# A change to a kernel

A Trainium2 kernel in raw Bass. Each change is traced through the code before it is run; then its result is given, and at the end why.

## The inputs

From the reference program:

~~~python
D_MODEL = 1024
BATCH = 1
SEQ = 256
DEPTH = 2
MEM_LEN = 256
ROPE_THETA = 500000.0
ROPE_FRAC = 4
LN_EPS = 1e-5
NEG_INF = -1e30
DEEPNORM_ALPHA = (2 * DEPTH) ** 0.25
DEEPNORM_BETA = (8 * DEPTH) ** -0.25
A_HEADS = 4
A_QK_DIM = D_MODEL // 32
A_V_DIM = 2 * A_QK_DIM
A_QBLK = 128
B_HEADS = 6
B_HEAD_DIM = D_MODEL // 16
B_GROUPS = ((128, 1), (512, 4), (2048, 16))
C_HEADS = 4
C_K_DIM = 3 * D_MODEL // 64
C_V_DIM = 3 * D_MODEL // 32
C_GATE_RANK = 16
C_GATE_TAU = 16.0
C_CHUNK = 16
IN_SPLITS = (
    A_HEADS * 2 * A_QK_DIM, A_HEADS * 2 * A_QK_DIM, A_HEADS * A_V_DIM,
    B_HEADS * B_HEAD_DIM, B_HEADS * B_HEAD_DIM, B_HEADS * B_HEAD_DIM,
    C_HEADS * C_K_DIM, C_HEADS * C_K_DIM, C_HEADS * C_V_DIM, C_HEADS * C_V_DIM,
    C_GATE_RANK,
)
IN_BOUNDS = tuple(int(c) for c in np.cumsum((0,) + IN_SPLITS))
IN_COLS = IN_BOUNDS[-1]
VALUE_SLOTS = (2, 5, 8)
XA_HEADS = 4
XA_HEAD_DIM = D_MODEL // XA_HEADS
N_EXPERTS = 8
TOP_K = 2
F_MOE = 7 * D_MODEL // 2
~~~

The reference program's inputs, by name, type and shape:

~~~text
x: float32 [1, 256, 1024]
mem: float32 [1, 256, 1024]
positions: int32 [1, 256]
w_in: float32 [2, 1024, 3088]
lam_q1: float32 [2, 32]
lam_k1: float32 [2, 32]
lam_q2: float32 [2, 32]
lam_k2: float32 [2, 32]
diff_norm_g: float32 [2, 64]
gla_wa2: float32 [2, 16, 192]
gla_ba: float32 [2, 192]
gla_norm_g: float32 [2, 96]
w_out: float32 [2, 1024, 1024]
ln_mix_g: float32 [2, 1024]
ln_mix_b: float32 [2, 1024]
xa_wq: float32 [2, 1024, 1024]
xa_wkv: float32 [2, 1024, 2048]
xa_wo: float32 [2, 1024, 1024]
ln_xa_g: float32 [2, 1024]
ln_xa_b: float32 [2, 1024]
ffd_w13: float32 [1, 1024, 5632]
ffd_w2: float32 [1, 2816, 1024]
moe_router: float32 [1, 1024, 8]
moe_w13: float32 [1, 8, 1024, 7168]
moe_w2: float32 [1, 8, 3584, 1024]
ln_ffn_g: float32 [2, 1024]
ln_ffn_b: float32 [2, 1024]
~~~

## The kernel

This version passes the check below. Parts that the changes do not touch are left out, as marked.

~~~python
import math
from contextlib import ExitStack
import numpy as np
import concourse.bass as bass
from concourse import mybir
F32 = mybir.dt.float32
I32 = mybir.dt.int32
F32R = mybir.dt.float32r
ALU = mybir.AluOpType
ACT = mybir.ActivationFunctionType
AX = mybir.AxisListType.X
P = 128
D = 1024
S = 256
T = S // P
KC = D // P
N = 512
DEPTH = 2
# ... lines 19 to 22 left out
AH, AQ, AV = 4, 32, 64
BH, BD = 6, 64
CH, CK, CV, CR = 4, 48, 96, 16
TAU = 16.0
XH, XD = 4, 256
A_Q, A_K, A_VAL = 0, 256, 512
B_Q, B_K, B_VAL = 768, 1152, 1536
C_Q, C_K, C_VAL, C_G, C_RANK = 1920, 2112, 2304, 2688, 3072
IN_COLS = 3088
F_DENSE = 2816
NE, F_MOE = 8, 3584
# ... lines 34 to 40 left out
IN_P, KV_P, OUT_P, Q_P, O_P = 6, 4, 2, 2, 2
# ... lines 42 to 49 left out
HALF_AT = {name: i for i, name in enumerate(DENSE_HALVES)}
# ... lines 51 to 56 left out
def high_homes():
    homes = {}
    turn = 0
    for l, n, g in SPLIT_HALVES:
# ... lines 61 to 71 left out
        else:
            stage = (n - IN_P - KV_P) // 2
            at = 2 * ((n - IN_P - KV_P) % 2) + g
# ... lines 75 to 83 left out
UNITS = 7
# ... lines 85 to 89 left out
LEVELS = 7
# ... lines 91 to 93 left out
def shape_constants():
# ... lines 95 to 103 left out
    level = np.zeros((P, LEVELS, P // 2), np.int32)
    for v in range(LEVELS):
        half = (P // 2) >> v
# ... lines 107 to 118 left out
def bass_decoder(nc, a, out):
    ctx = ExitStack()
    with ctx:
        def sb(name, shape, dt=F32):
            return ctx.enter_context(nc.sbuf_tensor(name, shape, dt))
        def sem(name):
            return ctx.enter_context(nc.semaphore(name))
# ... lines 126 to 132 left out
        ident, before, ones, place = (square[:, n, :] for n in range(4))
# ... lines 134 to 191 left out
        o_tok = late[:, 8192:10240].rearrange("p (t d) -> p t d", t=T)
        dec = late[:, 10240:14336].rearrange("p (v n) -> p v n", v=8)
# ... lines 194 to 202 left out
        memT = sb("memT", [P, KC, S])
        centred = memT[:, 0:D // S, :].rearrange("p c s -> p (c s)")
        h = sb("h", [P, T, IN_COLS])
        hflat = h[:, :, :].rearrange("p t n -> p (t n)")
        h_hi = h_r[:, :, :].rearrange("p t n -> p (t n)")[:, 0:F_DENSE // P * S].rearrange("p (c s) -> p c s", s=S)
        h_lo = late_r[:, 2048:2048 + F_DENSE // P * S].rearrange("p (c s) -> p c s", s=S)
        q_tok = h[:, :, 0:D]
        o_xa = h[:, :, D:2 * D]
# ... lines 211 to 217 stand in the diff
                "dec_early": late_r[:, 10240:12288], "keys": late_r[:, 4096:6144], "v_mem": late_r[:, 6144:8192],
                "probs": late_r[:, 14336:16384], "xT": xT_r[:, :, :].rearrange("p c s -> p (c s)")}
        high_split = {"h_qk": h_r[:, :, A_Q:B_VAL].rearrange("p t (s n) -> p s t n", s=2)[:, :, :, 0:N],
                      "h_gate": h_r[:, :, 2 * D:3 * D].rearrange("p t (s n) -> p s t n", s=2)}
        pT = qk[:, 0, :, :].rearrange("p n s -> p (n s)").rearrange("p (c s) -> p c s", c=8)
        memT_lo = sb("memT_lo", [P, KC, S], F32R)[:, :, :]
        mask_a = sb("mask_a", [P, T, S])
        mask_b = sb("mask_b", [P, T, S])
        level = sb("level", [P, LEVELS, P // 2], I32)
        lamv = sb("lamv", [P, DEPTH, 4, AQ])
        g_a = sb("g_a", [P, DEPTH, AV])
        g_c = sb("g_c", [P, DEPTH, CV])
# ... lines 230 to 243 left out
        oa_sq = decay_sum[:, :, :, :].rearrange("p b t s -> p (b t s)").rearrange("p (t n) -> p t n", t=T)
        lamp = sb("lamp", [P, 2, AQ])
        lams = sb("lams", [P, 4])
# ... lines 247 to 249 left out
        ps = ctx.enter_context(nc.psum_tensor("ps", [P, 8, N], F32))
# ... lines 251 to 261 left out
        acc_taken = [sem(f"acc_taken{b}") for b in range(4)]
        tp_ready = [sem(f"tp_ready{b}") for b in range(4)]
# ... lines 264 to 270 stand in the diff
        z_psum, z_abs, z_ln = sem("z_psum"), sem("z_abs"), sem("z_ln")
        angles, trig_ready = sem("angles"), sem("trig_ready")
# ... lines 273 to 278 left out
        gate_silu = sem("gate_silu")
        scores_ready, score_taken = sem("scores_ready"), sem("score_taken")
        max_ready, probs_ready, diff_ready = sem("max_ready"), sem("probs_ready"), sem("diff_ready")
        turn_ready, turn_taken, pv_done = sem("turn_ready"), sem("turn_taken"), sem("pv_done")
        oa_taken, dilated_taken = sem("oa_taken"), sem("dilated_taken")
        dec_diff, dec_exp = sem("dec_diff"), sem("dec_exp")
# ... lines 285 to 291 stand in the diff
        xo_ready, xo_taken = sem("xo_ready"), sem("xo_taken")
        var_ready, rstd_ready = sem("var_ready"), sem("rstd_ready")
# ... lines 294 to 318 left out
        vstep = sem("vstep")
        sstep = sem("sstep")
# ... lines 321 to 327 stand in the diff
                TURN[name, l] = 2 + 6 * l + n
        def acc_use(l, n):
            return l * L1_ACC + (n if n < IN_P else n - KV_P)
        def w_panel(l, n):
            def cols(w, c0, width=N):
                return w.rearrange("(c p) n -> p c n", p=P)[:, :, c0:c0 + width]
            for w, count in ((a["w_in"][l], IN_P), (a["xa_wkv"][l], KV_P), (a["w_out"][l], OUT_P),
# ... lines 335 to 344 left out
        def dense_src(l, n, g):
            src = w_panel(l, n)
# ... lines 347 to 365 left out
        def piece_bank(i):
            return (1, 1, 5, 7, 5, 2, 3, 1)[i]
        def piece_out(i):
            n, t = divmod(i, 2)
            if n < 2:
                return kT[:, 2 * i:2 * i + 2, :].rearrange("p c s -> p (c s)")
            return v_mem[:, t, (n - 2) * N:(n - 1) * N]
# ... lines 373 to 379 left out
        def wait_used(engine, index):
# ... lines 381 to 386 left out
            elif IN_P <= n < IN_P + KV_P:
                engine.wait_ge(kv_psum, 2 * KV_P * l + 2 * (n - IN_P) + 2)
# ... lines 389 to 396 stand in the diff
        @block.sync
        def _(sp):
# ... lines 399 to 401 left out
            sp.dma_start(ident, a["square"][:, 0, :]).then_inc(x_in, 16)
# ... lines 403 to 407 left out
            def load_constants():
# ... lines 409 to 420 left out
                ):
                    sp.dma_start(dst, src).then_inc(const_in, 16)
# ... lines 423 to 425 left out
            def load_ln(k):
# ... lines 427 to 430 left out
                for n, w in enumerate((g, b)):
                    sp.dma_start(ln_gb[:, n, :], a[w][l:l + 1, :].to_broadcast([P, D])).then_inc(ln_in, 16)
            def dense(l, n):
                for g in range(1 if n == L1 - 1 else 2):
                    at = HALF_AT[l, n, g]
                    if at == 0:
                        continue
                    if at >= DENSE_SLOTS:
                        wait_used(sp, at - DENSE_SLOTS)
                    sp.dma_start(raw_half(l, n, g), dense_src(l, n, g)).then_inc(dense_in[at % DENSE_SLOTS], 16)
# ... lines 441 to 460 left out
            def item_half(q, i, e):
                if q < 4 * MOE_PAIRS:
                    c0 = (q // 2 % 2) * F_MOE + q // 4 * N
                    r = 4 * (q % 2)
                    src = a["moe_w13"][0, e].rearrange("(c p) n -> p c n", p=P)[:, r:r + 4, c0:c0 + N]
                else:
                    r = 2 * (q - 4 * MOE_PAIRS)
                    src = a["moe_w2"][0, e].rearrange("(c p) n -> p c n", p=P)[:, r:r + 2, :]
                slot = ring[:, RAW_ORDER[q % RAW_SLOTS], :].rearrange("p (c n) -> p c n", c=4 if q < 4 * MOE_PAIRS else 2)
                sp.dma_start(slot, src).then_inc(raw_in[q % RAW_SLOTS], 16)
# ... lines 471 to 489 left out
            with sp.If(n_items > NE):
                with sp.Fori(NE, n_items) as i:
                    e = sp.value_load(table_i[0:1, bass.ds(i - (NE - 1), 1)], min_val=0, max_val=NE - 1)
                    item_halves(i, e)
            for m, (t, at) in enumerate(((0, slice(0, D)), (1, slice(0, N)), (1, slice(N, D)))):
                sp.wait_ge(ln_done, T * 5 + m + 1)
                sp.dma_start(out[0].rearrange("(t p) d -> p t d", p=P)[:, t, at], acc[:, t, at]).then_inc(out_done, 16)
            sp.wait_ge(out_done, 16 * 3)
        @block.gpsimd
        def _(pool):
            pool.memset(above[:, 0, :, :, :], 1.0).then_inc(warm_set, 1)
            pool.memset(mhalf[:, :], -0.5).then_inc(pstep, 1)
# ... lines 502 to 508 stand in the diff
            for l in range(DEPTH):
                pool.wait_ge(scores_ready, UNITS * l + 1)
                clear(1)
# ... lines 512 to 522 stand in the diff
                    power(POWERS * l + 3 + n, slice(n % T, n % T + 1))
        @block.scalar
        def _(act):
            step = [0]
            def done(ins):
                step[0] += 1
                ins.then_inc(sstep, 1)
                act.wait_ge(sstep, step[0])
            def take(l, n, t, dst, signal):
# ... lines 532 to 534 left out
                act.copy(dst, ps[:, b, :]).then_inc(signal, 1)
                act.wait_ge(signal, signal_count[signal.name] + 1)
                signal_count[signal.name] += 1
                act.sem_inc(acc_taken[b], 1)
# ... lines 539 to 552 left out
            def split_high(count):
                for _ in range(count):
                    k = dense_splits[0]
                    name = SPLIT_HALVES[k]
                    at = HALF_AT[name]
                    act.wait_ge(dense_in[at % DENSE_SLOTS], 16 * (at // DENSE_SLOTS + 1))
                    if HIGH_BEFORE[name]:
                        wait_used(act, HALF_AT[HIGH_BEFORE[name]])
                    act.copy(high_half(*name), as_high(raw_half(*name), *name)).then_inc(dense_hi, 1)
                    dense_splits[0] += 1
            def take_piece(l, i):
                act.wait_ge(kv_psum, 2 * KV_P * l + i + 1)
                act.copy(piece_out(i), ps[:, piece_bank(i), :]).then_inc(kv_act, 1)
# ... lines 566 to 568 left out
            )):
                act.dma_start(dst, src, allow_slow_non_contiguous=(n == 0)).then_inc(pos_in, 16)
            def first_high():
                act.wait_ge(first_in, 16)
                act.copy(high_half(*SPLIT_HALVES[0])[:, 0:2, :], raw_half(*SPLIT_HALVES[0])[:, 0:2, :]).then_inc(first_hi, 1)
            def rest_high():
                act.wait_ge(dense_in[0], 16)
                act.copy(high_half(*SPLIT_HALVES[0])[:, 2:4, :], raw_half(*SPLIT_HALVES[0])[:, 2:4, :]).then_inc(dense_hi, 1)
# ... lines 577 to 581 left out
            def high(q, i, first=False):
# ... lines 583 to 585 left out
                act.copy(w_hi[:, q % SPLIT_SLOTS, :], ring[:, RAW_ORDER[q % RAW_SLOTS], :]).then_inc(hi_ready, 1)
# ... lines 587 to 590 left out
            for l in range(DEPTH):
                for n in range(IN_P):
# ... lines 593 to 606 left out
                    if n == 1:
                        act.wait_ge(rank_in, 16 * (l + 1))
                        act.copy(wr_hi, w_rank[:, l, :, :]).then_inc(wr_high, 1)
                    if n == 2:
                        act.wait_ge(rankT_psum, l + 1)
                        act.copy(rankT, ps[0:CR, 4, 0:S]).then_inc(rankT_sb, 1)
                        act.wait_ge(lam_dots, l + 1)
                        act.activation(lams[:, 0:2], lams[:, 0:2], ACT.Exp).then_inc(lam_exps, 1)
# ... lines 615 to 619 left out
                    if n == 4:
                        split_high(1)
                        act.wait_ge(decT_psum, l + 1)
                        act.copy(tr[:, 14:16, :], ps[:, 6, :].rearrange("p (b s) -> p b s", b=2)).then_inc(decT_sb, 1)
# ... lines 624 to 630 left out
                        act.copy(cpad[:, :, CH:2 * CH, 0:CK],
                                 h[:, :, C_K:C_VAL].rearrange("p t (h k) -> p t h k", h=CH)).then_inc(cqk_ready, 1)
# ... lines 633 to 640 left out
                def exps(u):
                    act.wait_ge(max_ready, UNITS * l + u + 1)
                    for i in range(4):
                        w = P * ((u if u < 4 else i) % 2 + 1)
                        ins = act.activation(s4[:, u % 2, i, 0:w], s4[:, u % 2, i, 0:w], ACT.Exp,
                                             bias=nmax[:, u % 2, i:i + 1], accum_out=sums[:, 4 * u + i:4 * u + i + 1])
                    ins.then_inc(probs_ready, 1)
# ... lines 648 to 653 stand in the diff
                    c0, c1 = (0, 2) if u < 4 and u % 2 == 0 else (2, 6) if u < 4 else (0, 6)
                    if c0 == 0:
                        ins = act.copy(pT[:, 0:2, :], ps[:, 2, 0:2 * P].rearrange("p (c s) -> p c s", c=2))
                        if c1 > 2:
                            done(ins)
# ... lines 659 to 669 stand in the diff
                split_high(1)
                take_piece(l, 5)
# ... lines 672 to 674 left out
                take_piece(l, 6)
                act.wait_ge(level_scores, GSTEPS * (l + 1))
                for hp in range(2):
                    act.copy(stx[:, :, hp, :], ps[:, 4 + 2 * hp, 0:S].rearrange("p (b s) -> p b s", b=2))\
                        .then_inc(cross_taken, 1)
                for t in range(T):
                    act.wait_ge(gla_out, T * l + t + 1)
                    act.activation(gla_sq[:, t, :], ps[:, 2 + t, 0:CH * CV], ACT.Square).then_inc(gla_square, 1)
# ... lines 683 to 689 left out
                def cross_exps(t):
                    act.wait_ge(xmax_ready, T * l + t + 1)
                    for i in range(XH):
                        ins = act.activation(s4[:, t, i, :], cross_bank(t, i), ACT.Exp, bias=nmax[:, t, i:i + 1],
                                             scale=XD ** -0.5, accum_out=sums[:, 4 * t + i:4 * t + i + 1])
# ... lines 695 to 733 left out
                if l == 0:
                    for n in range(FFN_CHUNKS + 1):
                        if n < FFN_CHUNKS:
                            w = min(N, F_DENSE - n * N)
                            for t in range(T):
# ... lines 739 to 744 left out
                                act.sem_inc(acc_taken[t], 1)
# ... lines 746 to 761 left out
            def misc(j, i, dst, groups, signal):
# ... lines 763 to 765 left out
                act.copy(dst, ps[:, 6 + b, 0:groups * P].rearrange("p (c s) -> p c s", c=groups)).then_inc(signal, 1)
# ... lines 767 to 770 left out
            act.sem_inc(g_taken, 1)
            def take_y(i):
                for n in range(2):
# ... lines 774 to 777 left out
                    act.copy(y_hi[:, n * N:(n + 1) * N], ps[:, 4 + n, :]).then_inc(y_high, 1)
            def item(i, first=False):
                for q in range(SPLIT_SLOTS if first else 0, ITEM_HALVES):
                    high(q, i)
                    if first and q == 5:
                        act.wait_ge(gate_diff, 1)
                        act.activation(rmx[:, 2, :], rmx[:, 2, :], ACT.Exp).then_inc(gate_exp, 1)
# ... lines 785 to 813 left out
        def _(dve):
            step = [0]
            def done(ins):
                step[0] += 1
                ins.then_inc(vstep, 1)
                dve.wait_ge(vstep, step[0])
            signal_count = {h_dve.name: 0, q_dve.name: 0}
            def take(l, n, t, dst, signal):
# ... lines 822 to 827 left out
                dve.sem_inc(acc_taken[b], 1)
# ... lines 829 to 834 left out
            def norm_of(columns, width):
                done(dve.tensor_scalar(var[:, columns], var[:, columns], 1.0 / width, EPS, ALU.mult, ALU.add))
                dve.sem_inc(var_ready, 1)
            def layer_norm(k, xx, t, of_squares=None, parts=1):
# ... lines 839 to 844 left out
                dve.sem_inc(var_ready, 1)
# ... lines 846 to 849 left out
                for m in range(parts):
                    at = slice(m * D // parts, (m + 1) * D // parts)
                    done(dve.scalar_tensor_tensor(xx[:, at], xx[:, at], rstd[:, t:t + 1], ln_gb[:, 1, at], ALU.mult, ALU.add))
                    dve.sem_inc(ln_done, 1)
            def residual(l, n0, n, t):
# ... lines 855 to 859 left out
                dve.sem_inc(acc_taken[b], 1)
                done(dve.bn_stats(stats[:, t, n, :], xs))
            x_turns, dense_splits = [0], [0]
            def turn_split(m, tiles=range(T), low_into=None, high=x_hi, low=x_lo):
                for t in tiles:
                    for g in range(2):
                        x_turns[0] += 1
                        at = (slice(None), slice(4 * g, 4 * g + 4), slice(t * P, (t + 1) * P))
                        dve.wait_ge(x_split, x_turns[0])
                        into = low[at] if low_into is None else low_into[t][:, 4 * g:4 * g + 4, :]
                        dve.tensor_tensor(into, ps[:, 4 + 2 * t + g, :].rearrange("p (c s) -> p c s", c=4),
                                          high[at].bitcast(F32), ALU.subtract).then_inc(tp_taken[2 * t + g], 1)
            def split_low(count):
                for _ in range(count):
                    k = dense_splits[0]
                    name = SPLIT_HALVES[k]
                    dve.wait_ge(dense_hi, k + 1)
# ... lines 877 to 885 stand in the diff
                                  w_hi[:, q % SPLIT_SLOTS, :].bitcast(F32), ALU.subtract).then_inc(lo_ready, 1)
# ... lines 887 to 891 left out
            first_low(slice(0, 2))
            dve.wait_ge(dense_hi, 1)
            first_low(slice(2, 4)).then_inc(dense_lo, 1)
# ... lines 895 to 910 left out
            dve.sem_inc(angles, 1)
# ... lines 912 to 925 left out
            def level_exponents(v):
                half = (P // 2) >> v
                sums_v = decay_sum[:, :, :, :].rearrange("p a t s -> p (a t s)").rearrange("p (n w) -> p n w", w=2 * half)
                into = dec[:, v, :].rearrange("p (n w) -> p n w", w=2 * half)
# ... lines 930 to 937 left out
            for l in range(DEPTH):
                lam_init = 0.8 - 0.6 * math.exp(-0.3 * l)
                for n in range(IN_P):
# ... lines 941 to 958 left out
                    if n == 1:
# ... lines 960 to 962 left out
                        dve.sem_inc(lam_dots, 1)
                        done(dve.tensor_scalar(g_a[:, l, :], g_a[:, l, :], 1.0 - lam_init, None, ALU.mult))
                    if n == 2:
# ... lines 966 to 969 left out
                        dve.sem_inc(rope_done, 1)
                    if n == 3:
# ... lines 972 to 976 left out
                        dve.sem_inc(z_abs, 1)
# ... lines 978 to 1003 left out
                def masked_max(u):
                    U = UNITS * l + u
                    dve.wait_ge(scores_ready, U + 1)
# ... lines 1007 to 1017 left out
                    dve.sem_inc(score_taken, 1)
# ... lines 1019 to 1026 left out
                    dve.sem_inc(max_ready, 1)
                def difference(u):
# ... lines 1029 to 1039 stand in the diff
                                                       rs[:, 2 * j:2 * j + 1], s4[:, u % 2, 2 * j + 1, 0:w],
                                                       ALU.mult, ALU.add)
                    ins.then_inc(diff_ready, 1)
                masked_max(0)
                oa = o_tok[:, :, 0:S].rearrange("p t (h k) -> p t h k", h=AH)
                for u in range(UNITS):
                    if u + 1 < UNITS:
# ... lines 1047 to 1050 left out
                        split_low(1)
                    if u == 2:
# ... lines 1053 to 1073 stand in the diff
                        split_low(1)
                        dve.wait_ge(rstd_ready, POWERS * l + 1)
                    if u == 6:
                        rb = rstd[:, :].rearrange("p (t h) -> p t h", t=T).unsqueeze(3).to_broadcast([P, T, AH, AV])
                        done(dve.tensor_tensor(oa, oa, rb, ALU.mult))
                        gb = g_a[:, l, :].unsqueeze(1).to_broadcast([P, AH, AV])
                        for t in range(T):
                            dve.tensor_tensor(oa[:, t], oa[:, t], gb, ALU.mult)
                def dilated_output():
                    done(dve.reciprocal(rsum[:, 16:28], sums[:, 16:28]))
                    for t in range(T):
                        rv = rsum[:, 16 + t:28:2].unsqueeze(2).to_broadcast([P, BH, BD])
                        done(dve.tensor_tensor(o_tok[:, t, S:S + BH * BD].rearrange("p (h k) -> p h k", h=BH),
                                               ps[:, 1 - t, 0:BH * BD].rearrange("p (h k) -> p h k", h=BH), rv, ALU.mult))
                dve.wait_ge(dec_exp, l + 1)
                qk_all = tr[:, 10:14, :].rearrange("p b s -> p (b s)")
                def products(s):
                    half = P if s > LEVELS else P >> s
                    qs, ks = (qk_all[:, 2 * S * n:2 * S * (n + 1)].rearrange("p (m w) -> p m w", w=2 * half) for n in range(2))
                    ds = dec[:, s - 1, :].rearrange("p (m w) -> p m w", w=2 * half)
                    upper, lower = slice(half, 2 * half), slice(0, half)
                    if s <= 2:
# ... lines 1096 to 1110 stand in the diff
                    dve.wait_ge(level_scores, GSTEPS * l + s + 1)
# ... lines 1112 to 1125 stand in the diff
                split_low(1)
                dve.wait_ge(pv_done, UNITS * (l + 1))
                dilated_output()
                dve.sem_inc(dilated_taken, 1)
                for s in range(LEVELS + 1):
                    if s + 2 < GSTEPS:
                        products(s + 2)
                    combine(s)
# ... lines 1134 to 1139 stand in the diff
                    norm_of(slice(4 * t, 4 * t + 4), CV)
                for t in range(T):
                    dve.wait_ge(rstd_ready, POWERS * l + t + 2)
                    oc = o_tok[:, t, S + BH * BD:D].rearrange("p (h k) -> p h k", h=CH)
# ... lines 1144 to 1150 stand in the diff
                split_low(1)
                turn_split(TURN["mix", l], (1,))
                split_low(2)
                out_p = IN_P + KV_P
# ... lines 1155 to 1168 left out
                def cross_max(t):
# ... lines 1170 to 1173 left out
                    dve.sem_inc(xmax_ready, 1)
                def cross_output(t):
# ... lines 1176 to 1184 left out
                    dve.sem_inc(xo_taken, 1)
# ... lines 1186 to 1213 left out
                else:
                    pairs = [P, NE, NE]
                    def centre(t):
                        done(dve.bn_aggr(mv[:, t, :], stats[:, t, :, :]))
                        done(dve.tensor_scalar(var[:, t:t + 1], mv[:, t, 1:2], EPS, None, ALU.add))
                        dve.sem_inc(var_ready, 1)
# ... lines 1220 to 1224 left out
                    def scale(t, g):
                        at = slice(g * N, (g + 1) * N)
# ... lines 1227 to 1229 left out
                    def choose(t):
# ... lines 1231 to 1244 left out
                        dve.sem_inc(chosen_ready, 1)
# ... lines 1246 to 1256 left out
                    dve.sem_inc(ln_done, 1)
# ... lines 1258 to 1268 left out
                    dve.sem_inc(ln_done, 1)
                if l == 0:
                    for n in range(FFN_CHUNKS + 1):
                        if n < FFN_CHUNKS:
# ... lines 1273 to 1275 left out
                            for t in range(T):
# ... lines 1277 to 1284 left out
                                dve.sem_inc(acc_taken[2 + t], 1)
# ... lines 1286 to 1289 left out
                        if n >= 1:
                            m = n - 1
                            c = min(4, F_DENSE // P - 4 * m)
                            for t in range(T):
                                at = (slice(None), slice(4 * m, 4 * m + c), slice(t * P, (t + 1) * P))
                                dve.wait_ge(h_split, 2 * m + t + 1)
                                dve.tensor_tensor(h_lo[at],
                                                  ps[:, 4 + 2 * (m % 2) + t, 0:c * P].rearrange("p (c s) -> p c s", c=c),
                                                  h_hi[at].bitcast(F32), ALU.subtract).then_inc(hT_sb[t], 1)
# ... lines 1299 to 1306 left out
                    dve.sem_inc(router_scaled, 1)
# ... lines 1308 to 1328 left out
            dve.sem_inc(he_ready, 1)
            dve.sem_inc(y_split, 2)
# ... lines 1331 to 1340 left out
            def gate_logits():
# ... lines 1342 to 1346 left out
                dve.sem_inc(gate_diff, 1)
# ... lines 1348 to 1356 left out
            def extra_items(part):
# ... lines 1358 to 1375 left out
                else:
                    done(dve.tensor_scalar(table[:, 4:5], table[:, 0:1], -1.0, None, ALU.add))
                    done(dve.tensor_copy(table_i[:, :], table[:, :]))
                    dve.sem_inc(table_ready, 1)
# ... lines 1380 to 1437 left out
            dve.sem_inc(last_added, 1)
# ... lines 1439 to 1444 left out
        def _(pe):
# ... lines 1446 to 1492 left out
            def piece(l, i, chunks=range(KC)):
                n, t = divmod(i, 2)
                if chunks[0] == 0:
                    if i == 0:
                        pe.wait_ge(acc_taken[1], acc_use(l, 4) // 2 + 1)
# ... lines 1498 to 1504 stand in the diff
                    if n < 2:
                        block, c0 = divmod(step, 4)
                        parts = (2 * c0, 2 * c0 + 1)
                    else:
                        parts = (step,)
                    for k in parts:
                        g, c = divmod(k, 4)
                        if c == 0 and t == 0 and (n >= 2 or block == 0):
                            pe.wait_ge(dense_lo, SPLIT_AT[l, IN_P + n, g] + 1)
                        for m, (p, q) in enumerate(HI_LO):
                            rows_of = (memT_hi, memT_lo)[p]
                            weights = low_half(l, IN_P + n, g)[:, c, :] if q else high_chunk(l, IN_P + n, g, c)
                            first, last = k == 0 and m == 0, k == KC - 1 and m == 2
                            if n < 2:
                                ins = pe.matmul(ps[:, piece_bank(i), block * S:(block + 1) * S],
                                                weights[:, (2 * t + block) * P:(2 * t + block + 1) * P],
                                                rows_of[:, k, :], start=first, stop=last)
                            else:
                                ins = pe.matmul(ps[:, piece_bank(i), :], rows_of[:, k, t * P:(t + 1) * P], weights,
                                                start=first, stop=last)
                        if k == 3 and t == 1 and (n >= 2 or block == 1):
                            ins.then_inc(dense_used, 1)
                if chunks[-1] == KC - 1:
                    ins.then_inc(kv_psum, 1)
# ... lines 1529 to 1537 left out
            for l in range(DEPTH):
# ... lines 1539 to 1585 left out
                def turn_heads(r, bank):
                    for c in range(2):
                        blk = 2 * r + c
                        for t in range(T):
                            if blk < 4:
                                src = h[:, t, blk * P:(blk + 1) * P]
                            elif blk < 10:
                                src = h[:, t, B_Q + (blk - 4) * P:B_Q + (blk - 3) * P]
                            else:
                                src = cpad[:, t, 2 * (blk - 10):2 * (blk - 9), :].rearrange("p h k -> p (h k)")
# ... lines 1596 to 1616 left out
                def scores(u):
                    pe.wait_ge(score_taken, 4 * (UNITS * l + u)) if u or l else None
# ... lines 1619 to 1628 left out
                    ins.then_inc(scores_ready, 1)
                def turn_probs(u):
# ... lines 1631 to 1637 left out
                    for t in range(T):
                        if u < 4 and t != u % 2:
                            continue
                        for j in range(2):
                            src = s4[:, u % 2, 2 * j + (0 if u < 4 else t), :]
                            for kt in range(t + 1):
                                blk = j * (t + 1) + kt
                                ins = pe.transpose(ps[:, 2 + t, blk * P:(blk + 1) * P], src[:, kt * P:(kt + 1) * P], ident)
                    ins.then_inc(turn_ready, 1)
                def values(u):
# ... lines 1648 to 1654 stand in the diff
                        for j in range(2):
                            if u < 4:
                                hd = 2 * (u // 2) + j
                                o, v0 = ps[:, 0, t * S + AV * hd:t * S + AV * (hd + 1)], A_VAL + AV * hd
                            else:
                                hd = 2 * (u - 4) + j
                                o, v0 = ps[:, 1 - t, BD * hd:BD * (hd + 1)], B_VAL + BD * hd
# ... lines 1662 to 1664 left out
                    ins.then_inc(pv_done, 1)
# ... lines 1666 to 1669 left out
                for u in range(UNITS):
# ... lines 1671 to 1695 left out
                    elif u == 5:
                        piece(l, 3, range(7, 8))
                    else:
                        piece(l, 4, range(2, 6))
                    turn_probs(u)
                    piece(l, (0, 1, 1, 2, 3, 4, 4)[u], ((7,), (3,), (7,), (5,), (2, 3), (0, 1), (6, 7))[u])
                    values(u)
                pe.wait_ge(score_taken, 4 * UNITS * (l + 1))
                for s in range(GSTEPS):
# ... lines 1705 to 1712 stand in the diff
                        for pair in range(2):
                            for t in range(T):
                                b = 2 * pair + t
                                at = slice(t * P, (t + 1) * P)
                                for hp in range(2):
                                    r = slice(64 * hp, 64 * hp + 64)
                                    ins = pe.matmul(ps[:, 4 + 2 * hp, b * P:(b + 1) * P], tr[r, 12 + pair, at],
# ... lines 1720 to 1728 stand in the diff
                                r = slice(64 * hp, 64 * hp + 64)
                                ins = pe.matmul(ps[:, 4 + 2 * hp, pair * P:(pair + 1) * P], qk[r, s % 2, 1, pair * S:pair * S + P],
                                                qk[r, s % 2, 0, pair * P:(pair + 1) * P], start=True, stop=True)
                    ins.then_inc(level_scores, 1)
                    if s == 0:
                        piece(l, 5, range(0, 3))
                    elif s <= 3:
                        piece(l, 5, range(s + 2, s + 3))
                    elif s == 4:
                        piece(l, 5, range(6, 8))
                        piece(l, 6, range(0, 2))
# ... lines 1740 to 1767 stand in the diff
                pe.wait_ge(kv_act, KV_ACT * (l + 1))
                gemm(l, IN_P + KV_P, (1,))
                pe.wait_ge(ln_done, T * 3 * l + 1)
                turn_tile(TURN["x1", l], x, 0)
                gemm(l, IN_P + KV_P + 1, (1,))
                q_p = IN_P + KV_P + OUT_P
# ... lines 1774 to 1895 left out
                else:
# ... lines 1897 to 1912 left out
                    def rank(t):
                        pe.wait_ge(chosen_ready, t + 1)
                        at = ps[:, 5 - t, 0:NE]
# ... lines 1916 to 1981 left out
            pe.sem_inc(half_used, SPLIT_SLOTS)
# ... lines 1983 to 2006 left out
            def item(i, first=False):
                for q in range(4 * MOE_PAIRS):
# ... lines 2009 to 2017 left out
                    products(i, q, 2 * (n % 2) + g, xe_hi, xe_lo, chunks, slice(0, N)).then_inc(half_used, 1)
# ... lines 2019 to 2084 left out
~~~

## The check

Each version is built for the chip and then run in the instruction-level simulator with its race detector on. The run must end, and the outputs must be finite and agree with the reference within bounds. A version can fail by a data race, a semaphore race, a deadlock, NaN or inf, wrong values, a read of memory that it has not written, or a refusal by the build. The simulator fills memory that was never written with NaN and refuses most reads of bytes that still belong to an earlier tile.

## Change 1, to the kernel above

~~~diff
--- before.py
+++ after.py
@@ -211,7 +211,7 @@
         cpad = sb("cpad", [P, T, 3 * CH, 64])
         qk = sb("qk", [P, 2, 2, 2 * S])
         spare = ring[:, RAW_SLOTS - 1, :]
-        st = spare[:, 0:8 * P].rearrange("p (b h s) -> p b h s", b=4, h=2)
+        st = spare[:, 0:8 * P].rearrange("p (h b s) -> p h b s", b=4, h=2)
         stx = spare[:, 8 * P:12 * P].rearrange("p (b h s) -> p b h s", b=2, h=2)
         high = {"spare": ring_r[:, RAW_SLOTS - 1, :], "ring": ring_r[:, DENSE_SLOTS, :], "o_tok": late_r[:, 8192:10240], "dec_late": late_r[:, 12288:14336],
                 "qk": qk_r[:, :, :, :].rearrange("p m n s -> p (m n s)"), "tr": late_r[:, 2048:4096],
@@ -264,7 +264,7 @@
         tp_taken = [sem(f"tp_taken{b}") for b in range(4)]
         h_act, h_dve = sem("h_act"), sem("h_dve")
         kv_psum = sem("kv_psum")
-        kv_act, kv_dve = sem("kv_act"), sem("kv_dve")
+        kv_act = sem("kv_act")
         q_act, q_dve = sem("q_act"), sem("q_dve")
         wr_high, wr_ready = sem("wr_high"), sem("wr_ready")
         rankT_psum, rankT_sb = sem("rankT_psum"), sem("rankT_sb")
@@ -285,7 +285,7 @@
         level_ready, level_scores, level_taken = sem("level_ready"), sem("level_scores"), sem("level_taken")
         zeros_ready, cross_taken = sem("zeros_ready"), sem("cross_taken")
         gla_out, gla_square = sem("gla_out"), sem("gla_square")
-        gate_scaled = sem("gate_scaled")
+        oa_squared = sem("oa_squared")
         mixed = sem("mixed")
         xs_ready, xmax_ready, xp_ready = sem("xs_ready"), sem("xmax_ready"), sem("xp_ready")
         xturn_ready, xturn_taken = sem("xturn_ready"), sem("xturn_taken")
@@ -321,7 +321,7 @@
         pstep = sem("pstep")
         CONSTS = 13
         POWERS = 3 + 3 * T
-        KV_ACT, KV_DVE = 6, 2
+        KV_ACT = 8
         TURN = {"x0": 0, "mem": 1}
         for l in range(DEPTH):
             for n, name in enumerate(("mix", "x1", "q", "xa", "x2", "x3")):
@@ -389,8 +389,8 @@
             else:
                 u = acc_use(l, n)
                 engine.wait_ge(acc_ready[2 * (u % 2) + 1], u // 2 + 1)
-        def level_bank(s):
-            return 5 if s % 2 else 7
+        def level_bank(s, hp):
+            return (5 if s % 2 else 4) + 2 * hp
         def cross_bank(t, i):
             return ps[:, 4 + 2 * t + i // 2, i % 2 * S:(i % 2 + 1) * S]
         block = ctx.enter_context(nc.Block())
@@ -502,7 +502,7 @@
             pool.memset(cpad[:, :, :, CK:64], 0.0).then_inc(pstep, 1)
             pool.wait_ge(pstep, 2)
             def clear(parity):
-                pool.memset(qk[:, parity, :, :], 0.0).then_inc(zeros_ready, 1)
+                pool.memset(qk[:, parity, 1, :], 0.0).then_inc(zeros_ready, 1)
             def power(k, c):
                 pool.wait_ge(var_ready, k + 1)
                 pool.tensor_tensor(rstd[:, c], var[:, c], mhalf[:, c], ALU.pow).then_inc(rstd_ready, 1)
@@ -512,11 +512,6 @@
                 power(POWERS * l, slice(0, 8))
                 pool.wait_ge(pv_done, UNITS * (l + 1))
                 clear(0)
-                pool.wait_ge(gate_silu, l + 1)
-                for t in range(T):
-                    gate = h[:, t, C_G:C_RANK].rearrange("p (h k) -> p h k", h=CH)
-                    pool.tensor_tensor(gate, gate, g_c[:, l, :].unsqueeze(1).to_broadcast([P, CH, CV]), ALU.mult)\
-                        .then_inc(gate_scaled, 1)
                 for t in range(T):
                     power(POWERS * l + 1 + t, slice(4 * t, 4 * t + 4))
                 for n in range(3 * T):
@@ -648,6 +643,9 @@
                 exps(0)
                 split_high(1)
                 for u in range(UNITS):
+                    if u == 4:
+                        act.wait_ge(pv_done, UNITS * l + 4)
+                        act.copy(o_tok[:, :, 0:S], ps[:, 0, :].rearrange("p (t n) -> p t n", t=T)).then_inc(oa_taken, 1)
                     if u + 1 < UNITS:
                         exps(u + 1)
                     act.wait_ge(turn_ready, UNITS * l + u + 1)
@@ -659,11 +657,15 @@
                     if c1 == 6:
                         ins = act.copy(pT[:, 2:6, :], ps[:, 3, :].rearrange("p (c s) -> p c s", c=4))
                     ins.then_inc(turn_taken, 1)
-                    if u in (0, 4, 6):
-                        take_piece(l, (0, None, None, None, 2, None, 4)[u])
+                    for i in ((0,), (), (), (1,), (2,), (3,), (4,))[u]:
+                        take_piece(l, i)
+                    if u == 4:
+                        act.wait_ge(dec_diff, l + 1)
+                        act.wait_ge(oa_taken, l + 1)
+                        act.activation(oa_sq, o_tok[:, :, 0:S], ACT.Square).then_inc(oa_squared, 1)
+                        act.activation(dec[:, 0:4, :], dec[:, 0:4, :], ACT.Exp, scale=-1.0)
                     if u == 5:
-                        act.wait_ge(dec_diff, l + 1)
-                        act.activation(dec, dec, ACT.Exp, scale=-1.0).then_inc(dec_exp, 1)
+                        act.activation(dec[:, 4:8, :], dec[:, 4:8, :], ACT.Exp, scale=-1.0).then_inc(dec_exp, 1)
                     if u in (2, 3, 5):
                         split_high(1)
                 act.activation(h[:, :, C_G:C_RANK], h[:, :, C_G:C_RANK], ACT.Silu).then_inc(gate_silu, 1)
@@ -877,9 +879,6 @@
                     dve.tensor_tensor(as_high(low_half(*name), *name), as_high(raw_half(*name), *name),
                                       high_half(*name).bitcast(F32), ALU.subtract).then_inc(dense_lo, 1)
                     dense_splits[0] += 1
-            def take_piece(l, i):
-                dve.wait_ge(kv_psum, 2 * KV_P * l + i + 1)
-                dve.tensor_copy(piece_out(i), ps[:, piece_bank(i), :]).then_inc(kv_dve, 1)
             def low(q, i):
                 dve.wait_ge(hi_ready, ITEM_HALVES * i + (q + 1))
                 dve.tensor_tensor(w_lo[:, q % SPLIT_SLOTS, :], ring[:, RAW_ORDER[q % RAW_SLOTS], :],
@@ -1029,11 +1028,10 @@
                     dve.wait_ge(probs_ready, UNITS * l + u + 1)
                     rs = rsum[:, 4 * u:4 * u + 4]
                     done(dve.reciprocal(rs, sums[:, 4 * u:4 * u + 4]))
-                    done(dve.tensor_scalar(rs[:, 1::2], rs[:, 1::2], lams[:, 3:4], None, ALU.mult))
                     w = P * (u % 2 + 1)
                     for j in range(2):
                         ins = dve.tensor_scalar(s4[:, u % 2, 2 * j + 1, 0:w], s4[:, u % 2, 2 * j + 1, 0:w],
-                                                rs[:, 2 * j + 1:2 * j + 2], None, ALU.mult)
+                                                rs[:, 2 * j + 1:2 * j + 2], lams[:, 3:4], ALU.mult, ALU.mult)
                     done(ins)
                     for j in range(2):
                         ins = dve.scalar_tensor_tensor(s4[:, u % 2, 2 * j, 0:w], s4[:, u % 2, 2 * j, 0:w],
@@ -1053,21 +1051,14 @@
                         for v in range(2):
                             level_exponents(v)
                     if u == 3:
-                        take_piece(l, 1)
                         split_low(1)
                     if u == 4:
                         for v in range(2, LEVELS):
                             level_exponents(v)
                         cross_exponents()
                         dve.sem_inc(dec_diff, 1)
-                    if u == 6:
-                        take_piece(l, 3)
-                    if u == 4:
-                        dve.wait_ge(pv_done, UNITS * l + 4)
-                        done(dve.tensor_copy(o_tok[:, :, 0:S], ps[:, 0, :].rearrange("p (t n) -> p t n", t=T)))
-                        dve.sem_inc(oa_taken, 1)
                     if u == 5:
-                        done(dve.tensor_tensor(oa_sq, o_tok[:, :, 0:S], o_tok[:, :, 0:S], ALU.mult))
+                        dve.wait_ge(oa_squared, l + 1)
                         done(dve.tensor_reduce(var[:, :].rearrange("p (t h) -> p t h", t=T),
                                                oa_sq.rearrange("p t (h k) -> p t h k", h=AH), AX, ALU.add))
                         norm_of(slice(0, 8), AV)
@@ -1096,15 +1087,8 @@
                         dve.wait_ge(zeros_ready, 2 * l + s)
                     else:
                         dve.wait_ge(level_scores, GSTEPS * l + s - 1)
-                    if s <= LEVELS:
-                        into = qk[:, s % 2, 0, :].rearrange("p (b h n i) -> p b h n i", b=4, h=2, i=half)
-                        for hp in range(2):
-                            r = slice(64 * hp, 64 * hp + 64)
-                            q4, d4 = (v[r, :, upper].rearrange("p (b n) i -> p b n i", b=4) for v in (qs, ds))
-                            dve.tensor_tensor(into[r, :, hp], q4, d4, ALU.mult)
-                    else:
-                        dve.tensor_tensor(qk[:, s % 2, 0, 0:S].rearrange("p (m i) -> p m i", i=half), qs[:, :, upper],
-                                          ds[:, :, upper], ALU.mult)
+                    dve.tensor_tensor(qk[:, s % 2, 0, 0:S].rearrange("p (m i) -> p m i", i=half), qs[:, :, upper],
+                                      ds[:, :, upper], ALU.mult)
                     dve.tensor_tensor(qk[:, s % 2, 1, :].rearrange("p (m w) -> p m w", w=2 * half)[:, :, lower],
                                       ks[:, :, lower], ds[:, :, lower], ALU.mult).then_inc(level_ready, 1)
                 def combine(s):
@@ -1112,14 +1096,15 @@
                     if s == 0:
                         for hp in range(2):
                             src = ps[:, 4 + 2 * hp, :].rearrange("p (b q) -> p b q", b=4)
-                            ins = dve.tensor_tensor(st[:, :, hp], src, ident.unsqueeze(1).to_broadcast([P, 4, P]), ALU.mult)
+                            ins = dve.tensor_tensor(st[:, hp], src, ident.unsqueeze(1).to_broadcast([P, 4, P]), ALU.mult)
                     else:
                         half = P >> s
                         n = P // (2 * half)
-                        into = st.rearrange("p b h (n w) -> p (b h) n w", n=n)[:, :, :, half:]
-                        mask = level[:, s - 1, :].rearrange("p (n i) -> p n i", n=n).unsqueeze(1).to_broadcast([P, 8, n, half])
-                        ins = dve.copy_predicated(into, mask,
-                                                  ps[:, level_bank(s), :].rearrange("p (m n i) -> p m n i", m=8, n=n))
+                        mask = level[:, s - 1, :].rearrange("p (n i) -> p n i", n=n).unsqueeze(1).to_broadcast([P, 4, n, half])
+                        for hp in range(2):
+                            into = st[:, hp].rearrange("p b (n w) -> p b n w", n=n)[:, :, :, half:]
+                            src = ps[:, level_bank(s, hp), 0:S].rearrange("p (b n i) -> p b n i", b=4, n=n)
+                            ins = dve.copy_predicated(into, mask, src)
                     done(ins)
                     dve.sem_inc(level_taken, 1)
                 products(1)
@@ -1134,6 +1119,10 @@
                     if s == 2:
                         split_low(1)
                 split_low(1)
+                dve.wait_ge(gate_silu, l + 1)
+                for t in range(T):
+                    gate = h[:, t, C_G:C_RANK].rearrange("p (h k) -> p h k", h=CH)
+                    dve.tensor_tensor(gate, gate, g_c[:, l, :].unsqueeze(1).to_broadcast([P, CH, CV]), ALU.mult)
                 for t in range(T):
                     dve.wait_ge(gla_square, T * l + t + 1)
                     done(dve.tensor_reduce(var[:, 4 * t:4 * t + 4], gla_sq[:, t, :].rearrange("p (h k) -> p h k", h=CH), AX, ALU.add))
@@ -1144,7 +1133,6 @@
                     done(dve.tensor_tensor(oc, ps[:, 2 + t, 0:CH * CV].rearrange("p (h k) -> p h k", h=CH),
                                            rstd[:, 4 * t:4 * t + 4].unsqueeze(2).to_broadcast([P, CH, CV]), ALU.mult))
                     oc = o_tok[:, t, S + BH * BD:D]
-                    dve.wait_ge(gate_scaled, T * l + t + 1)
                     done(dve.tensor_tensor(oc, oc, h[:, t, C_G:C_RANK], ALU.mult))
                     dve.sem_inc(mixed, 1)
                 turn_split(TURN["mix", l], (0,))
@@ -1498,7 +1486,7 @@
                     if i == 1:
                         pe.wait_ge(kv_act, KV_ACT * l + 1)
                     if i == 4:
-                        pe.wait_ge(kv_act, KV_ACT * l + 2)
+                        pe.wait_ge(kv_act, KV_ACT * l + 3)
                     if i == 7:
                         pe.wait_ge(dilated_taken, l + 1)
                 for step in chunks:
@@ -1648,7 +1636,7 @@
                     pe.wait_ge(turn_taken, UNITS * l + u + 1)
                     if u == 4:
                         pe.wait_ge(oa_taken, l + 1)
-                        pe.wait_ge(kv_dve, KV_DVE * l + 1)
+                        pe.wait_ge(kv_act, KV_ACT * l + 2)
                     for t in range(T):
                         if u < 4 and t != u % 2:
                             continue
@@ -1705,8 +1693,7 @@
                     if s:
                         pe.wait_ge(level_ready, (GSTEPS - 1) * l + s)
                     if s == 1:
-                        pe.wait_ge(kv_act, KV_ACT * l + 3)
-                        pe.wait_ge(kv_dve, KV_DVE * (l + 1))
+                        pe.wait_ge(kv_act, KV_ACT * l + 5)
                     if s >= 2:
                         pe.wait_ge(level_taken, (LEVELS + 1) * l + s - 1)
                     if s == 0:
@@ -1720,9 +1707,11 @@
                                                     tr[r, 10 + pair, at], start=True, stop=True)
                     elif s <= LEVELS:
                         for b in range(4):
-                            at = slice(b * P, (b + 1) * P)
-                            ins = pe.matmul(ps[:, level_bank(s), at], qk[:, s % 2, 1, at], qk[:, s % 2, 0, at],
-                                            start=True, stop=True)
+                            at, up = slice(b * P, (b + 1) * P), slice(b * (P // 2), (b + 1) * (P // 2))
+                            for hp in range(2):
+                                r = slice(64 * hp, 64 * hp + 64)
+                                ins = pe.matmul(ps[:, level_bank(s, hp), up], qk[r, s % 2, 1, at], qk[r, s % 2, 0, up],
+                                                start=True, stop=True)
                     else:
                         for pair in range(2):
                             for hp in range(2):
@@ -1740,28 +1729,27 @@
                     elif s <= 6:
                         piece(l, 6, range(s - 3, s - 2))
                     elif s == 7:
-                        piece(l, 6, range(4, 6))
+                        piece(l, 6, range(4, 5))
                     else:
-                        piece(l, 6, range(6, 8))
-                        piece(l, 7, range(0, 1))
+                        piece(l, 6, range(5, 8))
                 pe.wait_ge(level_taken, (LEVELS + 1) * (l + 1))
                 for t in range(T):
-                    pe.wait_ge(kv_act, KV_ACT * l + 4 + t)
+                    pe.wait_ge(kv_act, KV_ACT * l + 6 + t)
                     if t == 1:
                         pe.wait_ge(cross_taken, 2 * (l + 1))
                     for hd in range(CH):
                         pair, hp = divmod(hd, 2)
                         o = ps[:, 2 + t, CV * hd:CV * (hd + 1)]
                         v0 = C_VAL + CV * hd
-                        ins = pe.matmul(o, st[:, 2 * pair + t, hp, :], h[:, t, v0:v0 + CV], start=True, stop=(t == 0))
+                        ins = pe.matmul(o, st[:, hp, 2 * pair + t, :], h[:, t, v0:v0 + CV], start=True, stop=(t == 0))
                         if t == 1:
                             ins = pe.matmul(o, stx[:, pair, hp, :], h[:, 0, v0:v0 + CV], start=False, stop=True)
                     ins.then_inc(gla_out, 1)
-                piece(l, 7, range(1, 6))
+                piece(l, 7, range(0, 5))
                 for t in range(T):
                     pe.wait_ge(mixed, T * l + t + 1)
                     turn_tile(TURN["mix", l], o_tok, t)
-                piece(l, 7, range(6, 8))
+                piece(l, 7, range(5, 8))
                 turned(TURN["mix", l], 0)
                 gemm_pair(l, IN_P + KV_P, 0)
                 turned(TURN["mix", l], 1)
~~~

### Trace

1. The diff, in order:
- `st` goes from (b h s) to (h b s); `kv_dve` is dropped; `gate_scaled` gives way to `oa_squared`; `KV_ACT` becomes 8.
- `level_bank(s, hp)` gives banks 5/7 for odd s and 4/6 for even s.
- Pool: `clear` covers only `qk[:, parity, 1, :]`; the gate product is removed.
- ACT: takes bank 0 to `o_tok` at u=4, takes pieces 0 to 4, squares `o_tok` into `oa_sq`, splits the `dec` Exp in two.
- DVE: loses `take_piece`, the `o_tok` copy and the square; folds `lams` into one `tensor_scalar`; writes unpadded queries; combines per hp; gains the gate product.
- PE: wait counts change; level matmuls contract 64 rows; pieces 6 and 7 are cut differently.

2. Piece counts. ACT takes pieces 0,1,2,3,4 at u=0,3,4,5,6, then 5 and 6. Piece 7 is the eighth; its take is in omitted lines. Before, DVE had 1 and 3, so 8 = 6 + 2. PE's waits: i==1 needs +1 (piece 0); i==4 needs +3 (piece 2, same bank 5); values(4) needs +2 (piece 1 out of bank 1); s==1 needs +5 (pieces 0 to 4); GLA needs 6+t (piece 5 out of bank 2, piece 6 out of bank 3). Each count names the right piece.

3. Can the longer ACT queue close a cycle? At u=3 ACT wants kv_psum 2; PE finishes piece 1 with chunk 7 at u=2. At u=4 ACT first wants `pv_done` 4 (values(3)), which needs turn_taken 4, given by ACT at u=3. Values(3) sits behind piece 2 chunk 5. Its later half of weights is first waited on at step 2 of the piece, and nothing ACT does after its u=3 turn feeds it. ACT then runs `exps(5)`, whose maximum DVE forms at u=4 before `dec_diff`.
ACT's `dec_diff` wait follows; DVE's u=4 block holds no printed wait on ACT any more. DVE at u=5 waits `oa_squared`, which needs piece 2. Its remaining chunks 6 and 7 meet no new `dense_lo` wait. Piece 3 ends at PE u=5 with `piece(l, 3, range(7, 8))`, ahead of piece 4, so ACT's take of 3 before `split_high(1)` does not depend on that split. Piece 4 ends before values(6). No cycle appears in the printed lines.

4. Does `oa_sq` destroy live data? It is a view of `decay_sum`, read by the level and cross exponents. ACT waits `dec_diff`, which DVE raises after `cross_exponents()`. The end of that helper is omitted, but the in-place Exp already depended on the same increment. `o_tok` is written by ACT's own copy, and `act.wait_ge(oa_taken, l + 1)` precedes the Square. DVE's reduction waits `oa_squared`; its in-place product on `oa` at u=6 comes after that, so neither the ACT write nor the ACT read is open.

5. The `o_tok` copy moves engines. Bank 0 is complete after pv_done 7l+4, which ACT waits; values(4) waits `oa_taken` before bank 0 is written again. `o_tok` is also a home for a high weight half, read by PE and by DVE's subtraction. PE finishes a half only after `dense_lo`, so a half that PE finished before values(3) implies the DVE read finished too. Which half lives there is omitted; the old copy needed the same PE bound.

6. The Exp halves cover v=0..3 and v=4..7, each once. The Trainium skill's PSUM page gives strict FIFO for the ScalarE queue, and the increment sits on the second instruction; no later ACT instruction overwrites the first part beforehand. DVE reads `dec` after `dec_exp`.

7. `tensor_scalar(..., rs, lams[:, 3:4], mult, mult)`: two [P,1] scalars in one instruction. The Trainium skill's VectorE page asks them to share a dtype; both are F32. The value is s4·rs·lam, as before up to rounding. The reciprocal is waited by `done`, and the old code read `lams` at this same place. Only rs[:, 2j] is used afterwards, and it was never scaled by lam.

8. Level products. At s=1, half=64: `qs` is [P,4,128], upper gives 4×64=256 columns, written to `0:S`. At s=3, half=16: 16 groups of 16, again 256. At s=7, half=1: 256 groups of 1. Block b therefore occupies columns 64b..64b+63, which is `up`. At s=8, half=128: 2×128 columns, matching the unchanged cross reads `pair * P`.
Keys fill the lower positions of all 512 columns, so the cleared region must be plane 1 whole, and it is. Plane 0 is read only in the 256 columns products wrote. Stale keys from s−2 give finite rows that `mask` rejects.
Write ordering: s=1 and s=2 wait `zeros_ready` 2l+1 and 2l+2. For parity 0 Pool waited all `pv_done`, so PE's reads of `pT` are over though plane 0 is no longer memset. For s≥3, level_scores 9l+s−1 means scores s−2 are finished.

9. Does dropping the zero padding mix heads? The padded operand used 128 rows with one half zero. Now both operands take rows 64hp..64hp+63, so each contraction is one head. The two row tiles go to banks 4/6 or 5/7. The PSUM page of the Trainium skill warns that different row tiles in one bank collide; here each hp has its own bank, and output is 4×64 fp32, 1 KiB of a bank.

10. Bank reuse. s=0 uses 4,6; s=1 uses 5,7 after pieces 2,3,4 left them, while combine(0) reads 4,6. s=2 returns to 4,6 with level_taken 8l+1, hence combine(0) finished. s=5 waits count 4, combine(3) finished in 5,7. s=7 waits 6, combine(5). s=8 waits 7, combine(6), and writes 4,6 while combine(7) reads 5,7; ACT's `stx` copies read 4,6. The mix turns follow level_taken 8(l+1) and the t=1 wait for `cross_taken` 2(l+1). No bank is shared.

11. Combine shapes: `st[:, hp]` is [P,4,128]; at s=3 `into` is [P,4,4,16], source 256 = 4·4·16, mask 64 = 4·16 broadcast over 4. s=0 writes every element of both hp, so no unwritten byte is merged. GLA reads `st[:, hp, 2 * pair + t, :]`, the same index order as b.

12. Gate product on DVE: `gate_silu` is waited and the product is in place. The following `done(tensor_reduce)` and later waits separate it from the final `oc` multiply, after earlier DVE work has completed in the FIFO. Does DVE see `g_c` loaded? Its const wait is omitted; DVE already reads `g_a` and `level` from the constants, so this stays slightly open. Pool's power waits still match `var_ready` increments.

13. Piece cuts. Piece 6: 0–1, 2, 3, 4, 5–7. Piece 7: 0–4, 5–7. Each chunk comes once, and k==3 of piece 7 stays in the same call, so `dense_used` keeps its place. Its first chunk now waits `dilated_taken` after GLA, which DVE raised before combine(0).

14. Weighing: no fault was established. The riskiest new access is ACT's Square into the `decay_sum` alias, closed by `act.wait_ge(dec_diff, l + 1)`; next is the two-bank level scheme, closed by the `level_taken` wait. What remains open is only the omitted constant wait and the homes of weight halves. The forecast is a pass.

Verdict before the run: it passes the check (chance of passing: 84 in 100).

### Result

The version passed the check. It also gave the right result on a Trainium2 chip.

## Why change 1 passed

A near version read memory that it had not written, or went out of bounds:

~~~text
RuntimeError: Attempt to read data for sbuf tensor qk (id: 59) accessed memory that's potentially conflicting with
  - qk_r (line 180, 
~~~

From that version to this one:

~~~diff
--- before.py
+++ after.py
@@ -284,5 +284,5 @@
         dec_diff, dec_exp = sem("dec_diff"), sem("dec_exp")
         level_ready, level_scores, level_taken = sem("level_ready"), sem("level_scores"), sem("level_taken")
-        cross_taken = sem("cross_taken")
+        zeros_ready, cross_taken = sem("zeros_ready"), sem("cross_taken")
         gla_out, gla_square = sem("gla_out"), sem("gla_square")
         oa_squared = sem("oa_squared")
@@ -502,9 +502,15 @@
             pool.memset(cpad[:, :, :, CK:64], 0.0).then_inc(pstep, 1)
             pool.wait_ge(pstep, 2)
+            def clear(parity):
+                pool.memset(qk[:, parity, 1, :], 0.0).then_inc(zeros_ready, 1)
             def power(k, c):
                 pool.wait_ge(var_ready, k + 1)
                 pool.tensor_tensor(rstd[:, c], var[:, c], mhalf[:, c], ALU.pow).then_inc(rstd_ready, 1)
             for l in range(DEPTH):
+                pool.wait_ge(scores_ready, UNITS * l + 1)
+                clear(1)
                 power(POWERS * l, slice(0, 8))
+                pool.wait_ge(pv_done, UNITS * (l + 1))
+                clear(0)
                 for t in range(T):
                     power(POWERS * l + 1 + t, slice(4 * t, 4 * t + 4))
@@ -1078,5 +1084,7 @@
                     ds = dec[:, s - 1, :].rearrange("p (m w) -> p m w", w=2 * half)
                     upper, lower = slice(half, 2 * half), slice(0, half)
-                    if s >= 3:
+                    if s <= 2:
+                        dve.wait_ge(zeros_ready, 2 * l + s)
+                    else:
                         dve.wait_ge(level_scores, GSTEPS * l + s - 1)
                     dve.tensor_tensor(qk[:, s % 2, 0, 0:S].rearrange("p (m i) -> p m i", i=half), qs[:, :, upper],
~~~

The easiest place to break is the key plane. `products(s)` writes keys only at `[:, :, lower]`, 256 of the 512 columns when `s <= LEVELS`. PE then reads every column as `qk[r, s % 2, 1, at]`. The other 256 columns must already have been written under the name `qk`, because `qk_r` is a home for weight halves over the same bytes.

`pool.memset(qk[:, parity, 1, :], 0.0)` supplies that write. `dve.wait_ge(zeros_ready, 2 * l + s)` places it before the products at s = 1 and s = 2, and PE follows through `level_ready`. Later steps find keys of earlier steps of the same parity, or zeros, there. The mask rejects the rows that those columns produce. Plane 0 no longer needs clearing: the products fill all of `0:S`, and PE reads only that.

The near version lacks the memset and the wait. Its message says that a read of `qk` met memory potentially conflicting with `qk_r`. The reader is not named; likely it is the PE key read at the first level. The rule, that in most reads bytes read under one name must not still belong to another tensor's write, comes from the message and the check. The near version was not run on a chip. The passing version was, with the right result.

The trace in hindsight. The forecast was right. Step 8 decided it: keys fill only the lower positions, so "the cleared region must be plane 1 whole, and it is", while plane 0 is read only in the 256 columns just written. It did not name the `qk_r` alias as what the memset guards against. Step 8 was too narrow in one point: the stale keys are not only those of s−2. At s = 5, for instance, column 20 still holds a key of s = 1, since s = 3 did not write it; the mask has to reject that row as well. The pass settles for the runs made the doubt of step 12 on the omitted wait for `g_c`, and those of steps 3 and 5 on omitted waits and on which weight half lives in `o_tok`; those steps rested partly on left-out lines.

To carry over. When a clear is narrowed or removed on a buffer that shares bytes with another named tensor, compare the columns the consumer reads with the columns the producer writes, and require an ordered write under the read's own name for the rest, even where a mask discards the result.
